# A change to a kernel

A Trainium2 kernel in Tile. Each change is traced through the code before it is run; then its result is given, and at the end why.

## The reference

~~~python
import math
import jax, jax.numpy as jnp
from jax import lax
import numpy as np
D_MODEL = 1024
BATCH = 1
SEQ = 1024
DEPTH = 2
DEC_BATCH = 1
DEC_SEQ = 32
PAST_LEN = 128
CHUNK = 64
N_A = DEPTH // 2
N_B = DEPTH - N_A
D_MIX = D_MODEL
CONV_W = 3
N_HEADS = 16
HEAD_DIM = D_MODEL // N_HEADS
D_ATT = N_HEADS * HEAD_DIM
D_FF = 2816
Q_BLOCK = 128
EPS = 1e-6
kernel_name = "yoco_shortconv_fox_convffn_step"
def _rmsnorm(x, g):
    xf = x.astype(jnp.float32)
    y = xf * lax.rsqrt(jnp.mean(xf * xf, axis=-1, keepdims=True) + EPS)
    return (y * g.astype(jnp.float32)).astype(x.dtype)
def _causal_dwconv(x, ctx, w):
    T = x.shape[1]
    xp = jnp.concatenate([ctx.astype(x.dtype), x], axis=1)
    y = xp[:, 0:T] * w[0]
    for i in range(1, CONV_W):
        y = y + xp[:, i:i + T] * w[i]
    return y, xp[:, T:]
def _mixer_a(h, ctx, w_in, conv_w, w_out):
    gb, gc, u = jnp.split(h @ w_in, 3, axis=-1)
    z, new_ctx = _causal_dwconv(gc * u, ctx, conv_w)
    return (gb * z) @ w_out, new_ctx
def _conv_ffn(h, ctx, w_up, conv_w, w_down):
    up = h @ w_up
    upc, new_ctx = _causal_dwconv(up, ctx, conv_w)
    g, v = jnp.split(upc, 2, axis=-1)
    return (jax.nn.silu(g) * v) @ w_down, new_ctx
def _fox_attend(q, k, v, cq, ck, qpos, kpos):
    s = jnp.einsum('bqhd,bkhd->bhqk', q, k).astype(jnp.float32) * (HEAD_DIM ** -0.5)
    s = s + jnp.swapaxes(cq, 1, 2)[..., :, None] - jnp.swapaxes(ck, 1, 2)[..., None, :]
    mask = kpos[None, :] <= qpos[:, None]
    s = jnp.where(mask, s, -jnp.inf)
    p = jax.nn.softmax(s, axis=-1)
    return jnp.einsum('bhqk,bkhd->bqhd', p.astype(v.dtype), v)
def _fox_mix(q, k_all, v_all, logf_all):
    B, T = q.shape[0], q.shape[1]
    Tk = k_all.shape[1]
    c = jnp.cumsum(logf_all.astype(jnp.float32), axis=1)
    cq = c[:, Tk - T:]
    kpos = jnp.arange(Tk)
    qpos = jnp.arange(Tk - T, Tk)
    if T % Q_BLOCK == 0:
        nb = T // Q_BLOCK
        qb = jnp.moveaxis(q.reshape(B, nb, Q_BLOCK, N_HEADS, HEAD_DIM), 1, 0)
        cqb = jnp.moveaxis(cq.reshape(B, nb, Q_BLOCK, N_HEADS), 1, 0)
        pb = qpos.reshape(nb, Q_BLOCK)
        ob = lax.map(lambda a: _fox_attend(a[0], k_all, v_all, a[1], c, a[2], kpos), (qb, cqb, pb))
        return jnp.moveaxis(ob, 0, 1).reshape(q.shape)
    return _fox_attend(q, k_all, v_all, cq, c, qpos, kpos)
def _trunk(x, sa, sf, past_k, past_v, past_logf,
           a_norm, w_a_in, a_conv_w, w_a_out, kv_norm, w_kv, b_f, b_norm, w_q, w_o,
           ffn_norm, w_ffn_up, ffn_conv_w, w_ffn_down, final_norm):
    B, T, _ = x.shape
    new_sa, new_sf = [], []
    k_new = v_new = logf_new = None
    k_all = v_all = logf_all = None
    for l in range(DEPTH):
        if l < N_A:
            y, st = _mixer_a(_rmsnorm(x, a_norm[l]), sa[l], w_a_in[l], a_conv_w[l], w_a_out[l])
            new_sa.append(st)
        else:
            j = l - N_A
            if j == 0:
                kvf = _rmsnorm(x, kv_norm) @ w_kv
                k_new = kvf[..., :D_ATT].reshape(B, T, N_HEADS, HEAD_DIM)
                v_new = kvf[..., D_ATT:2 * D_ATT].reshape(B, T, N_HEADS, HEAD_DIM)
                logf_new = jax.nn.log_sigmoid(kvf[..., 2 * D_ATT:].astype(jnp.float32)
                                              + b_f.astype(jnp.float32))
                if past_k is None:
                    k_all, v_all, logf_all = k_new, v_new, logf_new
                else:
                    k_all = jnp.concatenate([past_k.astype(k_new.dtype), k_new], axis=1)
                    v_all = jnp.concatenate([past_v.astype(v_new.dtype), v_new], axis=1)
                    logf_all = jnp.concatenate([past_logf.astype(jnp.float32), logf_new], axis=1)
            q = (_rmsnorm(x, b_norm[j]) @ w_q[j]).reshape(B, T, N_HEADS, HEAD_DIM)
            o = _fox_mix(q, k_all, v_all, logf_all)
            y = o.reshape(B, T, D_ATT) @ w_o[j]
        x = x + y
        f, st = _conv_ffn(_rmsnorm(x, ffn_norm[l]), sf[l], w_ffn_up[l], ffn_conv_w[l], w_ffn_down[l])
        new_sf.append(st)
        x = x + f
    return (_rmsnorm(x, final_norm), jnp.stack(new_sa), jnp.stack(new_sf),
            k_new, v_new, logf_new.astype(x.dtype))
def setup_inputs(seed: int = 0) -> dict:
    key = jax.random.key(seed)
    ks = jax.random.split(key, 24)
    f32 = jnp.float32
    nrm = lambda k, shape, s: jax.random.normal(k, shape, f32) * s
    gain = lambda k, shape: 1.0 + 0.01 * jax.random.normal(k, shape, f32)
    w_kv = nrm(ks[9], (D_MODEL, 2 * D_ATT + N_HEADS), D_MODEL ** -0.5)
    w_kv = w_kv.at[:, 2 * D_ATT:].multiply(0.1)
    return {
        "x_prompt": nrm(ks[0], (BATCH, SEQ, D_MODEL), 1.0),
        "x_sample": nrm(ks[1], (DEC_BATCH, DEC_SEQ, D_MODEL), 1.0),
        "state_conv_a": nrm(ks[2], (N_A, DEC_BATCH, CONV_W - 1, D_MIX), 1.0),
        "state_ffn_conv": nrm(ks[3], (DEPTH, DEC_BATCH, CONV_W - 1, 2 * D_FF), 1.0),
        "cache_k": nrm(ks[4], (DEC_BATCH, PAST_LEN, N_HEADS, HEAD_DIM), 1.0),
        "cache_v": nrm(ks[5], (DEC_BATCH, PAST_LEN, N_HEADS, HEAD_DIM), 1.0),
        "cache_logf": jax.nn.log_sigmoid(4.0 + 0.1 * jax.random.normal(ks[6], (DEC_BATCH, PAST_LEN, N_HEADS), f32)),
        "a_norm": gain(ks[7], (N_A, D_MODEL)),
        "w_a_in": nrm(ks[8], (N_A, D_MODEL, 3 * D_MIX), D_MODEL ** -0.5),
        "a_conv_w": nrm(ks[10], (N_A, CONV_W, D_MIX), CONV_W ** -0.5),
        "w_a_out": nrm(ks[11], (N_A, D_MIX, D_MODEL), D_MIX ** -0.5),
        "kv_norm": gain(ks[12], (D_MODEL,)),
        "w_kv": w_kv,
        "b_f": 4.0 + 0.1 * jax.random.normal(ks[13], (N_HEADS,), f32),
        "b_norm": gain(ks[14], (N_B, D_MODEL)),
        "w_q": nrm(ks[15], (N_B, D_MODEL, D_ATT), D_MODEL ** -0.5),
        "w_o": nrm(ks[16], (N_B, D_ATT, D_MODEL), D_ATT ** -0.5),
        "ffn_norm": gain(ks[17], (DEPTH, D_MODEL)),
        "w_ffn_up": nrm(ks[18], (DEPTH, D_MODEL, 2 * D_FF), D_MODEL ** -0.5),
        "ffn_conv_w": nrm(ks[19], (DEPTH, CONV_W, 2 * D_FF), CONV_W ** -0.5),
        "w_ffn_down": nrm(ks[20], (DEPTH, D_FF, D_MODEL), D_FF ** -0.5),
        "final_norm": gain(ks[21], (D_MODEL,)),
    }
def reference(x_prompt, x_sample, state_conv_a, state_ffn_conv, cache_k, cache_v, cache_logf,
              a_norm, w_a_in, a_conv_w, w_a_out, kv_norm, w_kv, b_f, b_norm, w_q, w_o,
              ffn_norm, w_ffn_up, ffn_conv_w, w_ffn_down, final_norm):
    weights = (a_norm, w_a_in, a_conv_w, w_a_out, kv_norm, w_kv, b_f, b_norm, w_q, w_o,
               ffn_norm, w_ffn_up, ffn_conv_w, w_ffn_down, final_norm)
    Bp = x_prompt.shape[0]
    sa0 = jnp.zeros((N_A, Bp, CONV_W - 1, D_MIX), x_prompt.dtype)
    sf0 = jnp.zeros((DEPTH, Bp, CONV_W - 1, 2 * D_FF), x_prompt.dtype)
    y_prompt, p_conv_a, p_ffn_conv, p_k, p_v, p_logf = _trunk(
        x_prompt, sa0, sf0, None, None, None, *weights)
    y_sample, s_conv_a, s_ffn_conv, s_k, s_v, s_logf = _trunk(
        x_sample, state_conv_a, state_ffn_conv, cache_k, cache_v, cache_logf, *weights)
    return (y_prompt, y_sample, p_conv_a, p_ffn_conv, p_k, p_v, p_logf,
            s_conv_a, s_ffn_conv, s_k, s_v, s_logf)
_drawn_inputs = setup_inputs
def setup_inputs(seed=0):
    import zlib
    import numpy as np
    out = dict(_drawn_inputs(seed))
    spreads = {}
    factors = {'cache_logf': 200.0,
     'a_norm': 3.829,
     'kv_norm': 157.76,
     'b_norm': 200.0,
     'ffn_norm': 26.765,
     'final_norm': 163.425,
     'cache_k': 29.063,
     'cache_v': 37.474}
    for name, (base, spread) in spreads.items():
        noise = np.random.default_rng([zlib.crc32(name.encode()), seed]).standard_normal(out[name].shape)
        drawn = base * np.exp(spread * noise) if base else spread * noise
        out[name] = __import__('jax').numpy.asarray(drawn.astype(out[name].dtype))
    for name, factor in factors.items():
        out[name] = (out[name] * factor).astype(out[name].dtype)
    return out
~~~

## The kernel

This version passes the check below. Parts that the changes do not touch are left out, as marked.

~~~python
from contextlib import ExitStack, contextmanager
from itertools import zip_longest
import numpy as np
import concourse.bass as bass
import concourse.bacc as bacc
import concourse.tile as tile
from concourse import mybir
from concourse.bass_utils import run_bass_kernel_spmd
from concourse.masks import make_identity
F32 = mybir.dt.float32
BF = mybir.dt.bfloat16
F32R = mybir.dt.float32r
AF = mybir.ActivationFunctionType
OP = mybir.AluOpType
D = 1024
SEQ = 1024
DEC = 32
PAST = 128
HEADS = 16
HD = 64
DFF = 2816
EPS = 1e-6
TT = SEQ + DEC
S0 = SEQ
# ... lines 25 to 31 stand in the diff
NF = DFF // 128
NP = HEADS // 2
# ... lines 34 to 43 stand in the diff
        return [(slice(*c), slice(*c))]
    return [(slice(a, b), slice(a + i * before - less, b + i * before - less)) for a, b, i in cut if a < b]
class Net:
    def __init__(self, ctx, tc, a):
        self.tc, self.nc, self.a = tc, tc.nc, a
        self.xp = ctx.enter_context(tc.tile_pool(name="xp", bufs=3 * NK))
        self.np_ = ctx.enter_context(tc.tile_pool(name="np", bufs=1))
        self.wp = ctx.enter_context(tc.tile_pool(name="wp", bufs=2))
        self.cp = ctx.enter_context(tc.tile_pool(name="cp", bufs=1))
        self.sm = ctx.enter_context(tc.tile_pool(name="sm", bufs=2))
        self.ps = ctx.enter_context(tc.tile_pool(name="ps", bufs=1, space=bass.MemoryType.PSUM))
        self.dr = ctx.enter_context(tc.tile_pool(name="dr", bufs=1, space=bass.MemoryType.DRAM))
        self.wide = True
        self.turn = 0
        self.xd = self.dr.tile([NK, 128, TT], F32, name="xd")
        self.last = []
        self.ready = []
    def keep(self, name, shape=None, dt=F32):
        return self.xp.tile(shape or [128, TT], dt, name=name, tag="x")
    def slot(self, name, shape=None, dt=F32, tag="slot", bufs=None):
        return self.ph.tile(shape or [128, TT], dt, name=name, tag=tag, **({"bufs": bufs} if bufs else {}))
    def temp(self, name):
        return self.slot(name, None, F32, *self.temps)
    @contextmanager
    def phase(self, bufs, temps=("slot", None)):
        self.temps = temps
# ... lines 70 to 76 stand in the diff
        tag = WIDE[self.turn % len(WIDE)]
        self.turn += 1
        return self.bank(tag)
    def const(self, name, src, shape):
        t = self.cp.tile(shape, F32, name=name)
        self.nc.sync.dma_start(t, src)
        return t
# ... lines 84 to 89 stand in the diff
        nc.vector.memset(self.ones, 1.0)
        self.epst = self.cp.tile([128, 1], F32, name="epst")
# ... lines 92 to 103 stand in the diff
            nc.scalar.activation(h[:, i:j], raw[:, i:j], AF.Copy)
            nc.vector.tensor_sub(l[:, i:j], raw[:, i:j], h[:, i:j].bitcast(F32))
        return h, l
    def split(self, src, name, gain=None, keep=True, cuts=((slice(0, TT), slice(0, TT)),)):
        nc = self.nc
        h, l = ((self.keep if keep else self.slot)(name + i, dt=F32R) for i in "hl")
        for d, p in cuts:
            if gain is None:
                self.high = nc.scalar.activation(h[:, d], src[:, p], AF.Copy)
# ... lines 113 to 118 left out
    def chain(self, ps, w, xs, c, ks=None):
        nc = self.nc
        n = len(xs)
        for i in ks or range(n):
            (xh, xl), (wh, wl) = xs[i], w[i]
            nc.tensor.matmul(ps, wh, xh[:, c[0]:c[1]], start=(i == 0), stop=False)
            nc.tensor.matmul(ps, wh, xl[:, c[0]:c[1]], start=False, stop=False)
            nc.tensor.matmul(ps, wl, xh[:, c[0]:c[1]], start=False, stop=(i == n - 1))
# ... lines 127 to 134 stand in the diff
        return ps
    def unit(self, src, xs, dst, before=0):
        nc = self.nc
        h, l = self.ready.pop(0) if self.ready else self.weights(src)
        w = [(h[:, k], l[:, k]) for k in range(NK)]
        if self.fresh:
            for t, c in zip(self.outer(w, xs, CH), CH):
                for p, d in spread(c, before):
                    nc.scalar.activation(dst[:, d], t[:, p.start - c[0]:p.stop - c[0]], AF.Copy)
# ... lines 144 to 153 left out
    def settle(self):
        for r, c in self.rstd(self.acc):
            for t, before in self.raws:
                for p, d in spread(c, before):
                    self.nc.vector.tensor_mul(t[:, d], t[:, d], r[:, p.start - c[0]:p.stop - c[0]])
# ... lines 159 to 167 left out
    def rstd(self, acc, cuts=CH):
# ... lines 169 to 171 left out
        for c in cuts:
            cs = slice(*c)
# ... lines 174 to 180 left out
            nc.vector.scalar_tensor_tensor(out[:, cs], e[:, cs], 1.5, out[:, cs], op0=OP.add, op1=OP.mult)
            yield out[:, cs], c
    def finish(self, units, acts, x):
        nc, g = self.nc, len(acts)
        ws = [self.weights(u, keep=True) for u in units]
        acc = self.np_.tile([128, TT], F32, name="acc")
        norm = self.rstd(acc, ENDS)
        for c in ENDS:
            cs, n = slice(*c), c[1] - c[0]
# ... lines 190 to 196 stand in the diff
            r, _ = next(norm)
            per = 2
            for m in range(0, NK, per):
                y = self.keep("y", [128, per, n])
                for i in range(per):
                    gain = self.gain[:, 5, m + i:m + i + 1]
                    if c is ENDS[-1] and m + per < NK:
                        nc.vector.scalar_tensor_tensor(y[:, i], x[m + i][:, cs], gain, r, op0=OP.mult, op1=OP.mult)
# ... lines 205 to 221 left out
    def down(self, units, acts, x, done=None):
        for _ in self.down_steps(units, acts, x, done):
            pass
    def down_steps(self, units, acts, x, done=None):
# ... lines 226 to 242 left out
    def normed(self, x, name, gain, first=False):
        acc = self.np_.tile([128, TT], F32, name="acc")
        parts = {}
        def f(m):
            parts[m] = self.split(x[m], name, None if gain is None else self.gain[:, gain, m:m + 1],
                                  cuts=[(slice(*c),) * 2 for c in (CH if first and m == 0 else ((0, TT),))])
# ... lines 249 to 251 left out
    def pipeline(self, n, group, make, down, done):
        acts, pend = [], None
        first = n % group
        groups = [list(range(first))] if first else []
        groups += [list(range(i, i + group)) for i in range(first, n, group)]
        for gi, g in enumerate(groups):
            mine = []
            for j, i in enumerate(g):
                mine.append(make(i))
                if j == 0 and pend and not (gi == len(groups) - 1):
                    down(*pend, None)
                    pend = None
            if pend:
                down(*pend, None)
            pend = (gi, mine)
        down(*pend, done)
    def convs(self, state, taps, n):
        t = self.slot("cv", [128, 11, n])
        st, cw, out = (t[:, i:j].rearrange("p i n -> p (i n)").rearrange("p (n i) -> p n i", n=n)
# ... lines 271 to 274 left out
    def mixer(self, x, parts, done):
        a, nc = self.a, self.nc
        xs = [parts[k] for k in range(NK)]
        st, cw, out = self.convs(a["st_a"], a["cw_a"], NK)
# ... lines 279 to 297 left out
    def ffn(self, l, x, parts, done):
        a, nc = self.a, self.nc
        xs = [parts[k] for k in range(NK)]
        st, cw, out = self.convs(a["st_f"][l], a["cw_f"][l], 2 * NF)
# ... lines 302 to 309 left out
        def make(t):
# ... lines 311 to 316 left out
            return self.split(v, "act", keep=False, cuts=spread((0, TT), PAD, PAD))
        def down(gi, acts, done):
            u = gi * 4 - 2 if gi else 0
            (self.down if done or gi < NF // 4 else self.finish)(a["w_down"][l, u:u + len(acts)], acts, x,
                                                                 *([done] if done else []))
        self.pipeline(NF, 4, make, down, done)
        nc.sync.dma_start(a["o_conv_f"][l], out)
    def masks(self):
# ... lines 325 to 333 stand in the diff
        raw = self.keep("wfr", [128, NK, H])
        nc.sync.dma_start(raw, a["w_f"])
        nc.vector.tensor_mul(raw, raw, self.gain[:, 2, :, None].to_broadcast([128, NK, H]))
        w = self.keep("wf", [128, NK, 48], F32R)
        nc.vector.memset(w.bitcast(F32), 0.0)
        nc.scalar.activation(w[:, :, 0:H], raw, AF.Copy)
# ... lines 340 to 346 stand in the diff
        z = self.keep("z", [H, TT])
        low = self.keep("zl", [H, TT])
        for t in CH:
            n = t[1] - t[0]
            ps = self.bank("s")
            for k, (xh, xl) in enumerate(xs):
                nc.tensor.matmul(ps[:48, :n], w[:, k], xh[:, t[0]:t[1]], start=(k == 0), stop=False)
                nc.tensor.matmul(ps[:48, :n], w[:, k], xl[:, t[0]:t[1]], start=False, stop=(k == NK - 1))
            nc.scalar.activation(low[:, t[0]:t[1]], ps[32:32 + H, :n], AF.Copy)
# ... lines 356 to 358 left out
        ps = self.bank("s")[:, :nb * H].rearrange("p (b h) -> p b h", h=H)
# ... lines 360 to 362 left out
        for rows, bs in ((128, slice(0, NK)), (ls, slice(NK, NK + 1))):
# ... lines 364 to 385 left out
        for _ in range(3):
# ... lines 387 to 389 left out
        nc.tensor.matmul(loc, tri, run, start=True, stop=True)
# ... lines 391 to 409 left out
        for src, dst, old in ((ek, self.kb, self.cb), (eq, self.qb, None)):
            t = self.keep("er", [4 * H, TT])
            for b0 in range(0, NK + 1, 4):
                ps = self.bank("s")
                n = min(512, TT - b0 * 128)
                for b in range(b0, min(NK + 1, b0 + 4)):
                    m = min(128, TT - b * 128)
                    nc.tensor.transpose(ps[:4 * H, (b - b0) * 128:(b - b0) * 128 + m],
                                        src[:m, b].rearrange("p h r -> p (h r)"), self.ident[:m, :m])
                if b0 + 4 > NK and old is not None:
                    nc.tensor.transpose(ps[:4 * H, 128:256], src[:, NK + 1].rearrange("p h r -> p (h r)"), self.ident)
                    told = self.keep("er2", [4 * H, PAST])
# ... lines 422 to 434 stand in the diff
        lo = dst.rearrange("p b (x c) -> p b x c", c=64)[:, :, 1:3]
# ... lines 436 to 546 stand in the diff
    def mix(self, s, j, probs, direct=None):
        nc = self.nc
        half = ORDER.index(j) % 2
# ... lines 550 to 566 stand in the diff
                    if kt > 2 * j + q:
                        continue
                    nc.tensor.transpose(ps[:, n:n + 128], probs[q][:, kt * 128:(kt + 1) * 128], self.ident)
                    n += 128
            pt = self.slot("pt", [128, 1024], F32R, "pt", 3)
            nc.scalar.activation(pt[:, :n], ps[:, :n], AF.Copy)
            nc.vector.tensor_sub(pt[:, 512:512 + n], ps[:, :n], pt[:, :n].bitcast(F32))
# ... lines 574 to 582 stand in the diff
        t = self.slot("ot", [128, 512], F32, "ot", 2)
        m = n * len(starts)
        nc.scalar.activation(t[own, :m], ob[other, :m], AF.Copy)
        nc.vector.tensor_add(t[own, :m], ob[own, :m], t[own, :m])
        if direct:
            for k, c in enumerate(starts):
                ks = slice(k * n, (k + 1) * n)
                oh, ol = (d[own, c:c + n] for d in direct)
                nc.scalar.activation(oh, t[own, ks], AF.Copy)
                nc.vector.tensor_sub(ol, t[own, ks], oh.bitcast(F32))
            return
        hi = self.slot("oh", [128, 512], F32R, "oh", 1)
        nc.scalar.activation(hi[own, :m], t[own, :m], AF.Copy)
        nc.vector.tensor_sub(t[own, :m], t[own, :m], hi[own, :m].bitcast(F32))
        for k, c in enumerate(starts):
            ks = slice(k * n, (k + 1) * n)
            nc.sync.dma_start(self.oh[h // 2][own, c:c + n], hi[own, ks].bitcast(F32))
            nc.sync.dma_start(self.ol[h // 2][own, c:c + n], t[own, ks])
# ... lines 601 to 607 stand in the diff
            qa, qb = t["qa"][:, q], t["qb"][:68, q]
            for dst, ka, kb in ((ps[:DEC, :PAST], s["ca"][:, i], s["cb"][:68, i]),
# ... lines 610 to 618 stand in the diff
        pt = self.slot("spt", [128, 2, 128], F32R, "pt", 3)
        for r, c in ((128, 0), (DEC, 2 * DEC)):
            cs = slice(c, c + 2 * DEC)
            nc.scalar.activation(pt[:r, 0, cs], ps[:r, cs], AF.Copy)
            nc.vector.tensor_sub(pt[:r, 1, cs], ps[:r, cs], pt[:r, 0, cs].bitcast(F32))
        ob = self.bank("o")
# ... lines 625 to 631 stand in the diff
                    n += 1
# ... lines 633 to 658 stand in the diff
        for t, src in zip(acts, (self.oh, self.ol)):
            t = t.bitcast(F32)
            if starts is None:
                nc.sync.dma_start(t, src[p])
                continue
            nc.sync.dma_start(t[0:64], src[p][0:64])
# ... lines 665 to 715 stand in the diff
            else:
                with self.tc.issue_after(self.last[-3].ins):
                    acts = [self.gather(p) for p in ps]
            if first == 0:
                for m in range(NK):
                    x[m] = self.keep(f"x{m}")
# ... lines 722 to 738 stand in the diff
def build(ctx, tc, a):
    net = Net(ctx, tc, a)
    nc = net.nc
    net.consts()
    x = [net.keep(f"x{m}") for m in range(NK)]
    for m in range(NK):
        for c in CH if m == 0 else ((0, TT),):
# ... lines 746 to 777 left out
def up_units(w):
    w = np.asarray(w)
    m = w.shape[1] // 128
    return np.ascontiguousarray(w.reshape(w.shape[0] // 128, 128, m, 128).transpose(2, 1, 0, 3)).reshape(m, 128, -1)
# ... lines 782 to 793 left out
    return np.ascontiguousarray(np.concatenate([np.zeros_like(s), s], axis=1).transpose(0, 2, 1))
def lay(i):
    i = {k: np.asarray(v) for k, v in i.items()}
    x = np.concatenate([i["x_prompt"][0].T, i["x_sample"][0].T], axis=1)
    wkv, wq = i["w_kv"], i["w_q"][0]
    gains = np.stack([i["a_norm"][0], i["ffn_norm"][0], i["kv_norm"], i["b_norm"][0], i["ffn_norm"][1], i["final_norm"]])
    return {
        "x": np.ascontiguousarray(x).reshape(NK, 128, TT),
        "gains": cols(gains),
        "w_in": up_units(i["w_a_in"][0]),
        "w_out": down_units(i["w_a_out"][0]),
        "st_a": state(i["state_conv_a"][0, 0]),
        "cw_a": np.ascontiguousarray(cols(i["a_conv_w"][0]).transpose(0, 2, 1)),
        "w_up": np.stack([up_units(w) for w in i["w_ffn_up"]]),
# ... lines 808 to 817 stand in the diff
        "c_f": np.ascontiguousarray(i["cache_logf"][0]),
    }
OUTS = {
    "o_y": (NK, 128, TT), "o_k": (NP, 128, TT), "o_v": (NP, 128, TT), "o_f": (SEQ + DEC, HEADS),
# ... lines 822 to 830 left out
    for n, shape in OUTS.items():
# ... lines 832 to 836 left out
def unlay(o):
# ... lines 838 to 842 left out
    kp, ks = tokens(o["o_k"])
    vp, vs = tokens(o["o_v"])
    fp, fs = c(o["o_f"][:SEQ]), c(o["o_f"][SEQ:])
    ca = o["o_conv_a"].transpose(2, 1, 0).reshape(4, D)
# ... lines 847 to 852 left out
~~~

## The check

Each version is built for the chip and then run in the instruction-level simulator with its race detector on. The run must end, and the outputs must be finite and agree with the reference within bounds. A version can fail by a data race, a semaphore race, a deadlock, NaN or inf, wrong values, a read of memory that it has not written, or a refusal by the build. The simulator fills memory that was never written with NaN and refuses most reads of bytes that still belong to an earlier tile. Tile gives a tile its slot at its first write; tiles of one tag take their slots in the order in which the code first writes them, while other ready work may be reordered; a deadlock over slots is found when the kernel is built.

## Change 1, to the kernel above

~~~diff
--- before.py
+++ after.py
@@ -25,7 +25,8 @@
 PAD = 2
 TC = TT + PAD
 CA = ((0, 384), (384, 768), (768, TT))
-HALF = ((slice(0, 64), slice(64, 128)), (slice(64, 128), slice(0, 64)))
+LO, HI = slice(0, 64), slice(64, 128)
+HALF = ((LO, HI), (HI, LO))
 CH = ((0, 352), (352, 704), (704, TT))
 ENDS = tuple((i, i + TT // 4) for i in range(0, TT, TT // 4))
 NK = D // 128
@@ -34,10 +35,10 @@
 SLOTS = 17
 NEG = -3.0e38
 ORDER = (0, 2, 1, 3)
-BANKS = dict(d=2, s=2, t=3, o=1)
-WIDE = ''.join(t * n for t, n in BANKS.items())
+BANKS = dict(d=(3, 512), s=(2, 1024), o=(1, 512))
+WIDE = ''.join(t * n for t, (n, _) in BANKS.items())
 AHEAD = 30
-LEAD = 11
+MATMULS = 6
 def spread(c, before, less=0):
     cut = [(max(c[0], a), min(c[1], b), i) for i, (a, b) in enumerate(((0, SEQ), (SEQ, TT)), 1)]
     if not before:
@@ -70,7 +71,8 @@
         with self.tc.tile_pool(name="ph", bufs=bufs) as self.ph:
             yield
     def bank(self, tag):
-        return self.ps.tile([128, 512], F32, name="pb_" + tag, tag=tag, bufs=BANKS[tag])
+        n, w = BANKS[tag]
+        return self.ps.tile([128, w], F32, name="pb_" + tag, tag=tag, bufs=n)
     def dbank(self):
         if not self.wide:
             return self.bank("d")
@@ -84,6 +86,9 @@
     def consts(self):
         nc, a = self.nc, self.a
         self.gain = self.const("gain", a["gains"], [128, 6, NK])
+        self.kq = self.cp.tile([128, 2, NK], F32, name="kq")
+        nc.vector.tensor_copy(self.kq[:, 0], self.gain[:, 2])
+        nc.vector.tensor_scalar(self.kq[:, 1], self.gain[:, 3], HD ** -0.5, None, op0=OP.mult)
         self.ident = self.cp.tile([128, 128], F32, name="ident")
         make_identity(nc, self.ident)
         self.ones = self.cp.tile([128, 128], F32, name="ones")
@@ -92,12 +97,15 @@
         nc.vector.memset(self.epst, EPS)
     def weights(self, src, gain=None, keep=False, cuts=((0, 8),)):
         nc = self.nc
-        raw = self.wp.tile([128, NK, 128], F32, name="wraw")
+        raw = self.wp.tile([128, NK, 128], F32, name="wraw", bufs=1)
         src = src.rearrange("p (k c) -> p k c", c=128)
         for i, j in cuts:
             nc.sync.dma_start(raw[:, i:j], src[:, i:j])
         if gain is not None:
-            nc.gpsimd.tensor_mul(raw, raw, self.gain[:, gain, :, None].to_broadcast([128, NK, 128]))
+            n = 128 // len(gain)
+            for i, g in enumerate(gain):
+                cs = slice(i * n, (i + 1) * n)
+                nc.gpsimd.tensor_mul(raw[:, :, cs], raw[:, :, cs], g[:, :, None].to_broadcast([128, NK, n]))
         h, l = (self.keep(n, [128, NK, 128], F32R) if keep else self.wp.tile([128, NK, 128], F32R, name=n)
                 for n in ("wh", "wl"))
         for i, j in cuts:
@@ -127,8 +135,7 @@
     def start(self, acc, fresh):
         self.acc, self.fresh, self.raws, self.rs = acc, fresh, [], None
     def outer(self, w, xs, cuts):
-        ps = [(self.dbank() if self.wide or len(cuts) < 3 else self.bank(t))[:, :c[1] - c[0]]
-              for c, t in zip(cuts, "ddt")]
+        ps = [self.dbank()[:, :c[1] - c[0]] for c in cuts]
         for k in range(NK):
             for t, c in zip(ps, cuts):
                 self.chain(t, w, xs, c, range(k, k + 1))
@@ -190,7 +197,7 @@
             self.turn = WIDE.index("o")
             for m in range(NK):
                 w = [tuple(t[:, i % 8] for t in ws[i // 8]) for i in range(m * g, m * g + g)]
-                ps = self.bank("dst"[m % 3])[:, :n]
+                ps = self.bank("ds"[m % 2])[:, :n]
                 self.chain(ps, w, acts, c)
                 nc.vector.tensor_add(x[m][:, cs], x[m][:, cs], ps)
                 self.square_add(x[m][:, cs], acc[:, cs], m, True)
@@ -325,9 +332,9 @@
         nc = self.nc
         jp = self.keep("jp", [128, 128], mybir.dt.int32)
         nc.gpsimd.iota(jp, pattern=[[1, 128]], base=0, channel_multiplier=-1)
-        self.mask = self.slot("mask", [128, 512], BF, "mask", 1)
+        self.mask = self.slot("mask", [128, SEQ], BF, "mask", 1)
         nc.vector.memset(self.mask, 0.0)
-        nc.vector.tensor_scalar(self.mask[:, 384:], jp, 0.0, NEG, op0=OP.is_gt, op1=OP.mult)
+        nc.vector.tensor_scalar(self.mask[:, SEQ - 128:], jp, 0.0, NEG, op0=OP.is_gt, op1=OP.mult)
     def forget(self, xs):
         nc, a = self.nc, self.a
         H, nb, ls = HEADS, NK + 2, TT - SEQ
@@ -340,7 +347,7 @@
         nc.vector.tensor_sub(w[:, :, 32:32 + H], raw, w[:, :, 0:H].bitcast(F32))
         bf = self.const("bf", a["b_f"], [128, H])
         tri = self.keep("tri", [128, 128])
-        nc.vector.tensor_scalar(tri, self.mask[:, 384:], 0.0, None, op0=OP.is_lt)
+        nc.vector.tensor_scalar(tri, self.mask[:, SEQ - 128:], 0.0, None, op0=OP.is_lt)
         nc.vector.tensor_add(tri, tri, self.ident)
         f, u, v, d, e, lf, base, c = (self.keep("f" + n, [128, nb, H]) for n in "zuvdelbc")
         nc.vector.memset(f, 0.0)
@@ -422,13 +429,12 @@
                     nc.scalar.activation(told, ps[:4 * H, 128:256], AF.Copy)
                     nc.sync.dma_start(old, told)
                 nc.scalar.activation(t[:, b0 * 128:b0 * 128 + n], ps[:4 * H, :n], AF.Copy)
-            nc.sync.dma_start(dst[:, 64:68], t)
+            nc.sync.dma_start(dst, t)
     def scratch(self):
-        self.kd, self.kb, self.qa, self.qb, self.vd, self.vs, self.cb, self.oh, self.ol = (
+        self.kb, self.qb, self.cb, self.oh, self.ol = (
             self.dr.tile(shape, F32, name=n) for n, shape in (
-                ("kd", [NP, 128, TT]), ("kbd", [HEADS, 68, TT]), ("qad", [HEADS, 128, TT]),
-                ("qbd", [HEADS, 68, TT]), ("vd", [HEADS, 128, NK, 128]), ("vsd", [NP, DEC, 256]),
-                ("cbd", [HEADS, 4, PAST]), ("ohd", [NP, 128, TT]), ("old", [NP, 128, TT])))
+                ("kbd", [HEADS, 4, TT]), ("qbd", [HEADS, 4, TT]), ("cbd", [HEADS, 4, PAST]),
+                ("ohd", [NP, 128, TT]), ("old", [NP, 128, TT])))
     def put(self, dst, src):
         nc = self.nc
         hi = dst.rearrange("p b (x c) -> p b x c", c=64)[:, :, 0:4:3]
@@ -436,111 +442,81 @@
         v = src.rearrange("p b (x c) -> p b x c", c=64)
         nc.scalar.activation(hi, v, AF.Copy)
         nc.vector.tensor_sub(lo, v, hi.bitcast(F32))
-    def halves(self, t, n):
-        nc = self.nc
-        h = self.slot("sh", [128, 384], F32R, "sh", 1)
-        l = self.slot("sl", [128, 384], F32R, "sl", 1)
-        nc.scalar.activation(h[:, :n], t, AF.Copy)
-        nc.vector.tensor_sub(l[:, :n], t, h[:, :n].bitcast(F32))
-        return h[:, :n].bitcast(F32), l[:, :n].bitcast(F32)
-    def keys(self, p, k, c):
-        nc, cs, hs = self.nc, slice(*c), slice(2 * p, 2 * p + 2)
-        nc.sync.dma_start(self.a["o_k"][p][:, cs], k)
-        h, l = self.halves(k, c[1] - c[0])
-        nc.sync.dma_start(self.kd[p][:, cs], h)
-        nc.sync.dma_start(self.kb[hs, 0:64, cs], l)
-    def queries(self, p, q, c):
-        nc, cs, hs = self.nc, slice(*c), slice(2 * p, 2 * p + 2)
-        h, l = self.halves(q, c[1] - c[0])
-        nc.sync.dma_start(self.qa[hs, 0:64, cs], h)
-        nc.sync.dma_start(self.qa[hs, 64:128, cs], l)
-        self.last.append(nc.sync.dma_start(self.qb[hs, 0:64, cs], h))
-    def values(self, p, v, c):
+    def stacks(self, h):
+        def new(name):
+            return self.slot(name, None, F32R, "stk", 4) if h % 3 == 2 else self.keep(name, dt=F32R)
+        s = {"h": h, **{n: new(n) for n in ("ka", "kb", "qa", "qb")}}
+        for n in ("kb", "qb"):
+            self.nc.gpsimd.memset(s[n][HI].bitcast(F32), 0.0)
+        return s
+    def fill(self, s, t, c):
+        nc, cs, h = self.nc, slice(*c), s["h"]
+        self.last.append(nc.sync.dma_start(self.a["o_k"][h // 2][HALF[h % 2][0], cs], t[LO]))
+        nc.scalar.activation(s["ka"][LO, cs], t[LO], AF.Copy)
+        nc.scalar.activation(s["qa"][HI, cs], t[HI], AF.Copy)
+        nc.vector.tensor_sub(s["ka"][HI, cs], t[LO], s["ka"][LO, cs].bitcast(F32))
+        nc.vector.tensor_sub(s["qa"][LO, cs], t[HI], s["qa"][HI, cs].bitcast(F32))
+        nc.scalar.activation(s["kb"][LO, cs], t[LO], AF.Copy)
+        nc.scalar.activation(s["qb"][LO, cs], t[HI], AF.Copy)
+    def rows(self, s):
+        for n, src in (("kb", self.kb), ("qb", self.qb)):
+            self.nc.sync.dma_start(s[n][64:68].bitcast(F32), src[s["h"]])
+    def values(self, p, vp, v, c):
         nc = self.nc
         cs = slice(*c)
         nc.sync.dma_start(self.a["o_v"][p][:, cs], v)
-        ps = self.bank("t")
+        ps = self.bank("d")
         b0, b1 = c[0] // 128, min(SEQ, c[1]) // 128
         n = b1 - b0
         for b in range(n):
             nc.tensor.transpose(ps[:, b * 128:(b + 1) * 128], v[:, b * 128:(b + 1) * 128], self.ident)
-        t = self.slot("vst", [128, 3, 256], F32R, "vst", 1)
         if c[1] == TT:
             o = S0 - c[0]
             nc.tensor.transpose(ps[:DEC, 384:], v[:, o:o + DEC], self.ident)
-            self.put(t[:DEC, n:n + 1], ps[:DEC, 384:][:, None])
-            nc.sync.dma_start(self.vs[p], t[:DEC, n].bitcast(F32))
-        self.put(t[:, :n], ps[:, :n * 128].rearrange("p (b c) -> p b c", c=128))
-        for i in range(2):
-            nc.sync.dma_start(self.vd[2 * p + i][:, b0:b1], t[:, :n, i * 128:(i + 1) * 128].bitcast(F32))
+            self.put(vp[:DEC, NK:], ps[:DEC, 384:][:, None])
+        self.put(vp[:, b0:b1], ps[:, :n * 128].rearrange("p (b c) -> p b c", c=128))
     def cached(self, p):
         nc, a = self.nc, self.a
-        cache = self.slot("cache", [128, 4, 2, PAST], F32R, "cache", 1)
-        raw = self.slot("craw", [128, 2, PAST], F32, "stage", 2)
-        nc.sync.dma_start(raw[:, 0], a["c_k"][p])
-        nc.sync.dma_start(raw[:, 1], a["c_v"][p])
+        cache = self.slot("cache", [128, 3, 2, PAST], F32R, "cache", 1)
+        raw = self.slot("craw", [128, 3, PAST], F32, "stage", 3)
+        nc.sync.dma_start(raw[LO, 0:2], a["c_k"][p].rearrange("(i d) c -> d i c", d=64))
+        nc.sync.dma_start(raw[:, 2], a["c_v"][p])
         ca, cb = cache[:, 0], cache[:, 1]
-        for i, (own, other) in enumerate(HALF):
-            nc.scalar.activation(ca[own, i], raw[own, 0], AF.Copy)
-            nc.vector.tensor_sub(cb[0:64, i], raw[own, 0], ca[own, i].bitcast(F32))
-            nc.sync.dma_start(ca[other, i].bitcast(F32), ca[own, i].bitcast(F32))
-            nc.sync.dma_start(cb[64:68, i].bitcast(F32), self.cb[2 * p + i])
+        nc.scalar.activation(ca[LO], raw[LO, 0:2], AF.Copy)
+        nc.vector.tensor_sub(ca[HI], raw[LO, 0:2], ca[LO].bitcast(F32))
+        nc.scalar.activation(cb[LO], raw[LO, 0:2], AF.Copy)
+        nc.sync.dma_start(cb[64:68].bitcast(F32), self.cb[2 * p:2 * p + 2].rearrange("i r c -> r i c"))
         vc = cache[:, 2:3].rearrange("p b h c -> p b (h c)")
-        vs = cache[:DEC, 3:4].rearrange("p b h c -> p b (h c)")
-        self.put(vc, raw[:, 1:2])
-        nc.sync.dma_start(vs[:, 0].bitcast(F32), self.vs[p])
-        return {"ca": ca, "cb": cb, "vc": vc, "vs": vs}
-    def load(self, h):
-        nc = self.nc
-        p, own = h // 2, HALF[h % 2][0]
-        def new(name):
-            return self.slot(name, None, F32R, "stk", 4) if h % 3 == 2 else self.keep(name, dt=F32R)
-        s = {n: new(n) for n in ("ka", "kb", "qa", "qb")}
-        s["vt"] = self.slot("vt", [128, NK, 128], F32R, "vt", 2)
-        f = {n: t.bitcast(F32) for n, t in s.items()}
-        s["h"] = h
-        nc.sync.dma_start(f["qa"], self.qa[h])
-        nc.sync.dma_start(f["qb"][:68], self.qb[h])
-        nc.sync.dma_start(f["ka"], self.kd[p][own][None].to_broadcast([2, 64, TT]))
-        nc.sync.dma_start(f["kb"][:68], self.kb[h])
-        nc.sync.dma_start(f["vt"], self.vd[h])
-        return s
+        self.put(vc, raw[:, 2:3])
+        return {"ca": ca, "cb": cb, "vc": vc}
     def soften(self, blocks, rows):
         nc = self.nc
         nb = len(blocks)
-        st = self.sm.tile([128, 8], F32, name="st", bufs=6)
-        for i, (banks, m, prob) in enumerate(blocks):
-            at = 0
-            for j, (ps, w) in enumerate(banks):
-                nc.vector.tensor_tensor_reduce(prob[:, at:at + w], ps[:rows, :w],
-                                               self.mask[:rows, 384 + m - w:384 + m] if j == len(banks) - 1
-                                               else self.mask[:rows, 0:1].to_broadcast([rows, w]),
-                                               -1.0, -NEG, OP.add, OP.min, st[:rows, 2 * j + i:2 * j + i + 1])
-                at += w
-        if len(blocks[-1][0]) == 2:
-            nc.vector.tensor_tensor(st[:rows, 0:nb], st[:rows, 0:nb], st[:rows, 2:2 + nb], op=OP.min)
-        for i, (banks, m, prob) in enumerate(blocks):
+        st = self.sm.tile([128, 6], F32, name="st", bufs=6)
+        for i, (ps, m, prob) in enumerate(blocks):
+            w, end = ps.shape[-1], SEQ - 128 + m
+            nc.vector.tensor_tensor_reduce(prob, ps, self.mask[:rows, end - w:end], -1.0, -NEG, OP.add, OP.min,
+                                           st[:rows, i:i + 1])
+        for i, (ps, m, prob) in enumerate(blocks):
             nc.scalar.activation(prob, prob, AF.Exp, bias=st[:rows, i:i + 1], scale=-1.0,
-                                 accum_out=st[:rows, 4 + i:5 + i])
-        nc.vector.reciprocal(st[:rows, 6:6 + nb], st[:rows, 4:4 + nb])
-        for i, (banks, m, prob) in enumerate(blocks):
-            nc.vector.tensor_scalar(prob, prob, st[:rows, 6 + i:7 + i], None, op0=OP.mult)
+                                 accum_out=st[:rows, 2 + i:3 + i])
+        nc.vector.reciprocal(st[:rows, 4:4 + nb], st[:rows, 2:2 + nb])
+        for i, (ps, m, prob) in enumerate(blocks):
+            nc.vector.tensor_scalar(prob, prob, st[:rows, 4 + i:5 + i], None, op0=OP.mult)
     def scores(self, s, j):
         nc = self.nc
         blocks = []
         for b in (2 * j, 2 * j + 1):
             q = slice(b * 128, (b + 1) * 128)
             n = (b + 1) * 128
-            banks = []
+            ps = self.bank("s")
             for k0 in range(0, n, 512):
                 ks = slice(k0, min(n, k0 + 512))
-                ps, w = self.bank("s"), min(n, k0 + 512) - k0
-                nc.tensor.matmul(ps[:, :w], s["qa"][:, q], s["ka"][:, ks], start=True, stop=False)
-                nc.tensor.matmul(ps[:, :w], s["qb"][:68, q], s["kb"][:68, ks], start=False, stop=True)
-                banks.append((ps, w))
+                nc.tensor.matmul(ps[:, ks], s["qa"][:, q], s["ka"][:, ks], start=True, stop=False)
+                nc.tensor.matmul(ps[:, ks], s["qb"][:68, q], s["kb"][:68, ks], start=False, stop=True)
             if j > 1 or b == 2 * j:
                 slot, at = self.slot("prob", [128, SEQ], F32, "prob", 4), 0
-            blocks.append((banks, 128, slot[:, at:at + n]))
+            blocks.append((ps[:, :n], 128, slot[:, at:at + n]))
             at += n
         self.soften(blocks, 128)
         return [b[2] for b in blocks]
@@ -550,17 +526,19 @@
         if half == 0:
             s["ob"] = self.bank("o")
         ob = s["ob"][:, half * 256:half * 256 + 256]
+        i = s["h"] % 2
+        vt = s["v"][:, :NK, i * 128:(i + 1) * 128]
         pend = []
         def av(b, pt, n):
             for kt in (2 * b, 2 * b + 1):
                 off = (kt - 2 * b) * 256
                 m = min(256, n - off)
                 for h in range(2):
-                    nc.tensor.matmul(ob[:, 256 - m:], s["vt"][:, kt], pt[:, h * 512 + off:h * 512 + off + m],
+                    nc.tensor.matmul(ob[:, 256 - m:], vt[:, kt], pt[:, h * 512 + off:h * 512 + off + m],
                                      start=(kt == 0 and h == 0), stop=(kt == 2 * j + 1 and h == 1),
                                      skip_group_check=True)
         for b in range(j + 1):
-            ps = self.bank("t")
+            ps = self.bank("d")
             n = 0
             for kt in (2 * b, 2 * b + 1):
                 for q in (0, 1):
@@ -574,9 +552,11 @@
             pend.append((b, pt, n))
             if len(pend) > 1:
                 av(*pend.pop(0))
+                yield 0.9
         av(*pend.pop(0))
         if half:
             self.join(s["h"], s["ob"], [b * 256 for b in ORDER[ORDER.index(j) - 1:ORDER.index(j) + 1]], 256, direct)
+        yield 0.9
     def join(self, h, ob, starts, n, direct=None):
         nc = self.nc
         own, other = HALF[h % 2]
@@ -601,7 +581,7 @@
     def sample(self, heads, s):
         nc = self.nc
         q = slice(S0, TT)
-        prob = self.slot("sprob", [128, 2, PAST + DEC], F32, "sprob", 1)
+        prob = self.slot("sprob", [128, 2, PAST + DEC], F32, "stage", 3)
         blocks = []
         for i, t in enumerate(heads):
             ps = self.bank("s")
@@ -610,9 +590,9 @@
                                 (ps[:DEC, PAST:PAST + DEC], t["ka"][:, q], t["kb"][:68, q])):
                 nc.tensor.matmul(dst, qa, ka, start=True, stop=False)
                 nc.tensor.matmul(dst, qb, kb, start=False, stop=True)
-            blocks.append(([(ps, PAST + DEC)], DEC, prob[:DEC, i]))
+            blocks.append((ps[:DEC, :PAST + DEC], DEC, prob[:DEC, i]))
         self.soften(blocks, DEC)
-        ps = self.bank("t")
+        ps = self.bank("d")
         for i in range(2):
             nc.tensor.transpose(ps[:, i * DEC:(i + 1) * DEC], prob[:DEC, i, :PAST], self.ident[:DEC, :DEC])
             nc.tensor.transpose(ps[:DEC, (2 + i) * DEC:(3 + i) * DEC], prob[:DEC, i, PAST:], self.ident[:DEC, :DEC])
@@ -625,7 +605,7 @@
         for i in range(2):
             dst = ob[:, i * DEC:(i + 1) * DEC]
             n = 0
-            for r, v, c in ((128, s["vc"], 0), (DEC, s["vs"], 2)):
+            for r, v, c in ((128, s["vc"], 0), (DEC, heads[0]["v"][:DEC, NK:], 2)):
                 for h in range(2):
                     nc.tensor.matmul(dst, v[:r, 0, i * 128:(i + 1) * 128], pt[:r, h, (c + i) * DEC:(c + i + 1) * DEC],
                                      start=(n == 0), stop=(n == 3), skip_group_check=True)
@@ -633,26 +613,24 @@
         for i in range(2):
             self.join(heads[i]["h"], ob[:, i * DEC:(i + 1) * DEC], [S0], DEC)
     def attend(self):
-        pend, heads = None, [self.load(0)]
+        pend = None
         for h in range(HEADS):
-            s = heads[h]
+            s = self.heads[h]
             if h % 2 == 0:
                 pair = self.cached(h // 2)
             for j in ORDER:
-                if j == ORDER[2] and h + 1 < HEADS:
-                    heads.append(self.load(h + 1))
                 pr = self.scores(s, j)
-                yield 0.107 * (4 * j + 3)
+                yield h, 0.107 * (4 * j + 3)
                 if pend:
-                    self.mix(*pend)
-                    yield 0.107 * (8 * pend[1] + 7)
+                    for cost in self.mix(*pend):
+                        yield h, cost
                 pend = (s, j, pr)
                 if h % 2 and j == ORDER[0]:
-                    self.sample(heads[h - 1:h + 1], pair)
-                    yield 2.0
+                    self.sample(self.heads[h - 1:h + 1], pair)
+                    yield h, 1.0
         self.acts = [self.gather(NP - 2), self.gather(NP - 1, [b * 256 for b in ORDER[:2]])]
-        self.mix(*pend, self.acts[-1])
-        yield 0.107 * (8 * pend[1] + 7)
+        for cost in self.mix(*pend, self.acts[-1]):
+            yield HEADS - 1, cost
     def gather(self, p, starts=None):
         nc = self.nc
         acts = [self.keep("act", dt=F32R) for _ in "hl"]
@@ -665,51 +643,63 @@
             for cs in [slice(c, c + 256) for c in starts] + [slice(SEQ, TT)]:
                 nc.sync.dma_start(t[64:128, cs], src[p][64:128, cs])
         return acts
-    def weave(self, main, total, other, steps, lead):
-        at, n = 0.0, 0
+    def weave(self, main, total, fillers):
+        head, at, n = None, 0.0, 0
         while True:
             with self.tc.high_priority(offset=AHEAD):
-                cost = next(main, None)
-            if cost is None:
-                break
-            while n < steps and n * total < (at + lead) * steps:
+                h, cost = next(main, (None, 0.0))
+            if h != head:
+                if head is not None:
+                    for _ in other:
+                        pass
+                if h is None:
+                    return
+                head, at, n = h, 0.0, 0
+                steps, other = fillers(h)
+            at += cost
+            while n < steps and n * total < at * steps:
                 n += 1
                 next(other, None)
-            at += cost
-        for _ in other:
-            pass
     def attention(self, x, parts, done):
         nc, a = self.nc, self.a
         xs = [parts[k] for k in range(NK)]
         self.scratch()
         self.masks()
         self.wide = False
+        self.heads, self.vs = [], {}
         forget = self.forget(xs)
-        def dense(p):
-            for src, scale, put, g in ((a["w_kv"][NP + p], 1.0, self.values, 2),
-                                       (a["w_kv"][p], 1.0, self.keys, 2),
-                                       (a["w_q"][p], HD ** -0.5, self.queries, 3)):
-                h, l = self.weights(src, g)
-                w = [(h[:, t], l[:, t]) for t in range(NK)]
-                if self.fresh:
-                    raw = self.temp("raw")
-                    for t, c in zip(self.outer(w, xs, CA), CA):
-                        nc.scalar.activation(raw[:, c[0]:c[1]], t, AF.Copy)
-                    self.raws.append((raw, 0))
-                    self.fresh = 0
-                    self.settle()
-                    for c in CA:
-                        put(p, raw[:, c[0]:c[1]], c)
-                    yield
-                    continue
-                for cs in (CA[:1], CA[1:]) if p == NP - 1 and put == self.queries else zip(CA):
-                    for d, c in zip(self.outer(w, xs, cs), cs):
-                        n = c[1] - c[0]
-                        t = self.slot("stage", [128, 384], F32, "stage", 2)
-                        nc.vector.scalar_tensor_tensor(t[:, :n], d, scale, self.rs[:, c[0]:c[1]],
-                                                       op0=OP.mult, op1=OP.mult)
-                        put(p, t[:, :n], c)
+        def dense(src, gain, put):
+            h, l = self.weights(src, gain)
+            w = [(h[:, t], l[:, t]) for t in range(NK)]
+            if self.fresh:
+                raw = self.temp("raw")
+                for t, c in zip(self.outer(w, xs, CA), CA):
+                    nc.scalar.activation(raw[:, c[0]:c[1]], t, AF.Copy)
+                self.raws.append((raw, 0))
+                self.fresh = 0
+                self.settle()
+                for c in CA:
+                    put(raw[:, c[0]:c[1]], c)
+                yield
+                return
+            for c in CA:
+                d, n = self.dbank()[:, :c[1] - c[0]], c[1] - c[0]
+                for k in range(NK):
+                    self.chain(d, w, xs, c, range(k, k + 1))
+                    if k % 2 and k + 1 < NK:
                         yield
+                t = self.slot("stage", [128, 384], F32, "stage", 3)
+                nc.vector.tensor_mul(t[:, :n], d, self.rs[:, c[0]:c[1]])
+                put(t[:, :n], c)
+                yield
+        def keys(h):
+            s = self.stacks(h)
+            self.heads.append(s)
+            s["v"] = self.vs[h // 2]
+            yield from dense(a["w_kq"][h], (self.kq[:, 0], self.kq[:, 1]), lambda t, c: self.fill(s, t, c))
+        def values(p):
+            vp = self.vs[p] = self.slot("vp", [128, NK + 1, 256], F32R, "vp", 2)
+            yield from dense(a["w_v"][p], (self.gain[:, 2],), lambda t, c: self.values(p, vp, t, c))
         def outs(ps, first, done=None):
             if done:
                 acts = self.acts
@@ -722,17 +712,34 @@
                     with self.tc.issue_after(self.last[-1].ins):
                         nc.sync.dma_start(x[m], self.xd[m])
             yield from self.down_steps(a["w_o"][first:first + len(ps)], acts, x, done)
-        def filler():
-            for p in range(1, NP):
-                yield from dense(p)
-            for every, ps, first in ((2, range(0, 4), 0), (4, range(4, 6), 4)):
-                for i, _ in enumerate(outs(ps, first)):
-                    if i % every == every - 1:
-                        yield
-        for _ in zip_longest(dense(0), forget):
+        def mixed(h, vals):
+            other = keys(h)
+            for i, _ in enumerate(other):
+                yield
+                if i % 2 and vals:
+                    next(vals, None)
+                    yield
+            self.rows(self.heads[h])
+        half = {}
+        def fillers(h):
+            if h == HEADS - 1:
+                def last():
+                    yield from outs(range(0, 4), 0)
+                    yield from outs(range(4, 6), 4)
+                return 6 * NK, last()
+            p = h // 2 + 1
+            if p < NP and h % 2 == 0:
+                half[p] = values(p)
+                next(half[p], None)
+            v = half.get(p)
+            return 18 if v else 12, mixed(h + 1, v)
+        def first():
+            yield from values(0)
+            yield from keys(0)
+        for _ in zip_longest(first(), forget):
             pass
-        self.wide = False
-        self.weave(self.attend(), 208.0, filler(), 9 * (NP - 1) + 3 * NK // 2 + 3 * NK // 4, LEAD)
+        self.rows(self.heads[0])
+        self.weave(self.attend(), 13.0, fillers)
         self.wide = True
         for _ in outs(range(6, 8), 6, done):
             pass
@@ -808,10 +815,10 @@
         "w_down": np.stack([down_units(w, (2, 4, 4, 4, 4, 4)) for w in i["w_ffn_down"]]),
         "st_f": np.stack([state(s) for s in i["state_ffn_conv"][:, 0]]),
         "cw_f": np.stack([np.ascontiguousarray(cols(w).transpose(0, 2, 1)) for w in i["ffn_conv_w"]]),
-        "w_kv": up_units(wkv[:, :2 * D]),
+        "w_v": up_units(wkv[:, D:2 * D]),
+        "w_kq": up_units(np.stack([wkv[:, :D].reshape(D, HEADS, HD), wq.reshape(D, HEADS, HD)], axis=2).reshape(D, 2 * D)),
         "w_f": np.ascontiguousarray(wkv[:, 2 * D:].reshape(NK, 128, HEADS).transpose(1, 0, 2)),
         "b_f": np.ascontiguousarray(np.broadcast_to(i["b_f"], (128, HEADS))),
-        "w_q": up_units(wq),
         "w_o": down_units(i["w_o"][0], (4, 2, 2)),
         "c_k": np.ascontiguousarray(i["cache_k"][0].transpose(1, 2, 0)).reshape(NP, 128, PAST),
         "c_v": np.ascontiguousarray(i["cache_v"][0].reshape(PAST, NP, 128).transpose(1, 0, 2)),
~~~

### Trace

1. The hunks in order, without judgement.
- `LO`/`HI`: named partition slices; `HALF` is unchanged in value.
- `BANKS`: d=3×512, s=2×1024, o=1×512 columns; tag `t` goes; `WIDE` becomes `dddsso`.
- `kq`: a [128,2,NK] constant; `weights` takes a tuple of gains; `wraw` drops to one buffer.
- `outer`, `finish`: bank choice only.
- `masks`: 1024 columns, triangle in the last 128.
- `scratch`: kb and qb in DRAM shrink to 4 rows per head.
- `stacks`, `fill`, `rows` replace `keys`, `queries`, `halves`, `load`; `values` writes the SBUF tile `vp`.
- `cached`, `soften`, `scores`, `mix`, `sample`: new layouts; `mix` becomes a generator.
- `attend`, `weave`, `dense`, `mixed`, `fillers`: new interleaving.
- `lay`: `w_v` and `w_kq` replace `w_kv` and `w_q`.

2. PSUM size. Three d banks, two s tiles of 4 KiB (four banks) and one o bank give 8, which is all of it. Does one matmul cross a bank? In `scores`, `ks = slice(k0, min(n, k0 + 512))` stops at column 512, so b=7 uses 0:512 and 512:1024, each with its own `start=True`. The Trainium skill's PSUM page limits a matmul output and its flag clearing to one 2 KiB bank, so neither start clears the other's bits. The reduction over 1024 columns reads two banks in one instruction, which the advanced-details page allows on TRN2. The printed users of bank `t` are converted; lines 364-409 of `forget` are partly unseen.

3. Mask. For prompt blocks `end = SEQ - 128 + 128 = 1024`, and w=128 takes 896:1024, the triangle. For w=1024 it takes 0:1024. For the sample, m=32, end=928, w=160 takes 768:928: 128 zero columns, then the triangle's first 32. `st` columns are i, 2+i and 4+i with at most two blocks, inside 6. These indices agree.

4. Weights. `np.stack(..., axis=2)` makes, for each head, 64 k columns followed by 64 q columns, so `t[LO]` is k and `t[HI]` is q. With two gains n=64; k takes gain 2, q takes gain 3 times 1/8. Both share `self.rs`, as both norms are over the same x. The fresh branch runs in `values(0)`, which `first()` starts before `keys(0)`.

5. Score algebra. `ka` is [kh; kl], `qa` is [ql; qh], so the first matmul gives ql·kh + qh·kl. `kb`[LO] is kh and `qb`[LO] is qh, giving qh·kh, plus rows 64:68 with the forget terms. For the cache, `ca` is [kh; kl] and `cb` is [kh; rows]. Every product is there once. In `fill` both inputs of each subtract start on the same partition (0 or 64), so the quadrant warning on the VectorE page does not apply.

6. V tiles. `vp` is [128,9,256]; `vt = s["v"][:, :NK, i*128:...]` picks a head. `values` yields 12 times for p≥1; one `next` in `fillers` and six per head over two heads make 13, which finishes it. The two-slot tags hold V and K weights together; a later K takes the slot released by the earlier K, as slots come from the free pool.

7. Stack slots. Heads 0 and 1 use `x` slots, head 2 uses `stk`, head 3 `x` again after head 0 is done. Does `keys(0)`, now beside `forget`, exhaust the 24 `x` slots? The yields and tile lifetimes of `forget` lie in lines left out, so the total cannot be formed.

8. Are the operands of head h+1 written before `attend` reads them? `weave` does `h, cost = next(main, ...)` first and only then `if h != head: ... for _ in other: pass`. `attend` yields the new head only after `pr = self.scores(s, j)`. So the scores of head h+1 at j=0 are traced before the leftover of `mixed(h + 1, v)` is drained. What that needs from `fill` is columns 0:256, since j=0 uses blocks 0 and 1.

9. How far is the filler by then? Score costs per head sum to 0.107·(3+11+7+15)=3.852; the `mix` yields within head 0 are 1+3+2, or 5.4. So at=9.252. With 18 steps, 9.252·18/13=12.81, so n reaches 13. Thirteen nexts are four full pairs (eight key yields) plus one. Each cut takes 4 yields, so cuts 0:384 and 384:768 are filled. `self.heads[1]` exists and columns 0:256 of all four stacks' data rows are written. That part is safe. A middle even head: at=3.852+9.0=12.852, product 17.8, n=18; all data filled.

10. Does step 9 cover the forget rows? They are written by `self.rows(self.heads[h])`, placed after the loop of `mixed`. With V the loop yields 12+6=18 times, and `fillers` gives exactly 18 steps. The 18th `next` suspends at the final `yield`; `self.rows` would need a 19th. Without V (h=14) it yields 12 times against 12 steps: the same. In head 0 only 13 are reached. Hence for every head from 1 to 15, `rows` runs only in the drain `for _ in other`, after `scores(s, 0)` of that head has been traced. Head 0 alone is right: `self.rows(self.heads[0])` precedes `weave`.

11. What do those matmuls read? `s["qb"][:68, q]` and `s["kb"][:68, ks]` include partitions 64:68. `stacks` has `self.nc.gpsimd.memset(s[n][HI].bitcast(F32), 0.0)`, so the bytes are written and are zero. That closes the question of unwritten memory and NaN: the read is of zeros. The row DMA comes later in trace order, so Tile orders it behind the read. `high_priority` changes scheduling, not the traced dependency, and no race follows. The result is scores without the term cq−ck for queries 0:255 of heads 1 to 15. Blocks j=2, 1, 3 are traced after the drain and get the rows. The sample call also follows the yield and the drain.

12. Is the missing term large enough to show? `kv_norm` is scaled by about 158 and the f columns by 0.1, so the gate logits have spread near 16 around 4; log-sigmoid averages some −4 to −5. Over 256 tokens the term runs to about a thousand. Scores have spread near 31,000, so softmax is almost one-hot, with typical top gaps near 10,000. A few per cent of 15·256 rows pick another key, on the order of a hundred. Each replaces a whole head's output with another value row, and `y_prompt` carries it through the last FFN. That is far above rounding error.

13. Remaining places. `cached` orders `raw` and `cb` with matching [64,2,128] and [4,2,128] shapes. In `dma_start(dst, t)`, dst [16,4,TT] has the same shape as the former slice. `self.last` now holds the `o_k` stores, and `[-3]` exists.

14. Weighing. The fault of step 10 is certain on every schedule, because the trace order fixes it: the forget rows arrive after the first score block of 15 heads, and the zero fill keeps it finite. A slot shortage around `forget` is only possible and rests on unseen lines. The forecast is finite but wrong values in the prompt output; the residual doubt is whether the check's bounds tolerate the flipped rows.

Verdict before the run: it gives wrong values (chance of passing: 10 in 100).

### Result

The version gave wrong values.

~~~text
output 0 (1, 1024, 1024): relative error 2.587e-02 (under 2e-2 is asked for); farthest at (0, 227, 123): -115.62703704833984 for -204.53909301757812
output 1 (1, 32, 1024): relative error 1.453e-04 (under 2e-2 is asked for); farthest at (0, 19, 803): -115.58995056152344 for -116.03227996826172
output 2 (1, 1, 2, 1024): relative error 6.466e-07 (under 2e-2 is asked for); farthest at (0, 0, 1, 133): 43.406105041503906 for 43.40616989135742
output 3 (2, 1, 2, 5632): relative error 1.248e-06 (under 2e-2 is asked for); farthest at (1, 0, 0, 5368): 3.2320377826690674 for 3.23187255859375
output 4 (1, 1024, 16, 64): relative error 1.478e-06 (under 2e-2 is asked for); farthest at (0, 0, 6, 13): 102.56979370117188 for 102.56847381591797
output 5 (1, 1024, 16, 64): relative error 1.479e-06 (under 2e-2 is asked for); farthest at (0, 870, 14, 0): -435.0779724121094 for -435.0768127441406
output 6 (1, 1024, 16): relative error 1.601e-06 (under 2e-2 is asked for); farthest at (0, 649, 12): -15.401800155639648 for -15.401899337768555
output 7 (1, 1, 2, 1024): relative error 6.113e-07 (under 2e-2 is asked for); farthest at (0, 0, 1, 458): 26.668285369873047 for 26.66835594177246
output 8 (2, 1, 2, 5632): relative error 1.263e-06 (under 2e-2 is asked for); farthest at (1, 0, 0, 5581): -49.31676483154297 for -49.31693649291992
output 9 (1, 32, 16, 64): relative error 1.504e-06 (under 2e-2 is asked for); farthest at (0, 20, 15, 47): -283.6679992675781 for -283.66693115234375
output 10 (1, 32, 16, 64): relative error 1.508e-06 (under 2e-2 is asked for); farthest at (0, 20, 8, 38): -198.94802856445312 for -198.94683837890625
output 11 (1, 32, 16): relative error 1.779e-06 (under 2e-2 is asked for); farthest at (0, 4, 12): -3.757225751876831 for -3.7573022842407227
~~~

## Trying a fix

Step 10 found it: `self.rows(self.heads[h])` in `mixed` is traced after `scores(s, 0)` of heads 1 to 15. Only output 0 exceeds 2e-2, at 2.587e-02, and its farthest token, 227, lies in the first 256 queries. The rows must precede those scores.

~~~diff
--- before.py
+++ after.py
@@ -716,9 +716,10 @@
             other = keys(h)
             for i, _ in enumerate(other):
+                if i == 0:
+                    self.rows(self.heads[h])
                 yield
                 if i % 2 and vals:
                     next(vals, None)
                     yield
-            self.rows(self.heads[h])
         half = {}
         def fillers(h):
~~~

The first filler step now traces `rows`, after `stacks` has zeroed the upper halves and after `forget` has filled the DRAM rows; even head 0 reaches 13 steps before the next head's scores. No tile or yield is added, and `fill` touches other partitions of `kb` and `qb`. The earlier transfer may wait in its queue for the stack's slot, but the memset already waits for it. A second numerical fault remains a small risk. Chance of passing: 90 in 100.

The patched version passed the check.

The run confirms that loading the rows at the first filler step brings every output within its bound; the patched version was not run on a chip. The patch cures the fault and gives up no interleaving. `weave` still drains after `scores(s, 0)`, so columns 0:256 of `fill` rest on the paced count, 13 steps in head 0. Moving that drain ahead of the scores would remove the dependence. The memset is now unneeded.

## Why change 1 failed

The rule is Tile's: a read gets what was written earlier in the trace, and Tile orders a later write behind that read. Before the change, `load(h + 1)` was traced whole at `ORDER[2]` of head h, with all 68 rows of `qb` and `kb`, so no score of the next head could precede them. The failing program holds the same order on a chip, so the values there would be wrong too (not run).

The trace in hindsight. The forecast was right. Step 10 decided it, by counting 18 yields against 18 steps; step 11 rightly took the memset as the reason for finite values. The recount agrees: 3.852 + 5.4 = 9.252 and 12.81, so 13 calls for head 0; 12.852 gives 17.8, so 18. Step 9's count now carries the patched version too, since the data columns still come from paced calls.

In step 5, "Every product is there once" is loose: ql·kl is left out, as it was in the kernel before the change.

Step 7 rested on left-out lines of `forget`, and step 6 on slots coming from the free pool; the build and both runs ended without a slot fault. Step 12's sizes were estimates that no printed number confirms, though the sample output stayed at 1.453e-04, as its place after the drain implies. Step 14's doubt about the bounds was fair: the error was only about 1.3 times the bound.

To carry over. When generators are interleaved so that one fills tiles another reads, every write that a read needs must be traced before it. Either a drain runs before the read, or the paced `next` calls must reach the write. Code after the producer's last yield takes one call more than there are yields. A zero fill can turn such a late write into finite wrong values.
